# A change to a kernel

A Trainium2 kernel in Tile. Each change is traced through the code before it is run; then its result is given, and at the end why.

## The inputs

From the reference program:

~~~python
D_MODEL = 1024
BATCH = 1
SEQ = 512
DEPTH = 1
A_HEADS = 8
A_LAT = 128
A_HEAD_DIM = 64
IDX_HEADS = 8
IDX_DIM = 64
TOPK_MAX = 256
B_HEADS = 8
B_KV_HEADS = 2
B_HEAD_DIM = 64
WINDOW = 128
BLOCK = 128
N_BUCKETS = 32
MAX_DISTANCE = 128
N_BIAS_HEADS = A_HEADS + B_HEADS
N_GROUPS = 4
EXPERTS_PER_GROUP = 8
N_EXPERTS = N_GROUPS * EXPERTS_PER_GROUP
EXPERT_TOPK = 2
D_EXPERT = 256
ALPHA = (2 * DEPTH) ** 0.25
BETA = (8 * DEPTH) ** -0.25
LN_EPS = 1e-5
RMS_EPS = 1e-6
IN_WIDTHS = (A_HEADS * A_LAT, A_LAT, IDX_HEADS * IDX_DIM, IDX_DIM, IDX_HEADS,
             B_HEADS * B_HEAD_DIM, B_KV_HEADS * B_HEAD_DIM, B_KV_HEADS * B_HEAD_DIM, D_MODEL, D_MODEL)
IN_WIDTH = (A_HEADS * A_LAT + A_LAT + IDX_HEADS * IDX_DIM + IDX_DIM + IDX_HEADS
            + B_HEADS * B_HEAD_DIM + 2 * B_KV_HEADS * B_HEAD_DIM + 2 * D_MODEL)
kernel_name = "hybrid_dsa_swa_sink_hmoe_deepnorm"
_drawn_inputs = setup_inputs
def setup_inputs(seed: int = 0) -> dict:
    key = jax.random.key(seed)
    ks = jax.random.split(key, 20)
    f32 = jnp.float32
    def nrm(k, shape, scale):
        return jax.random.normal(k, shape, f32) * scale
    a_width = A_HEADS * A_HEAD_DIM
    b_width = B_HEADS * B_HEAD_DIM
    return {
        "x": nrm(ks[0], (BATCH, SEQ, D_MODEL), 1.0),
        "w_in": nrm(ks[1], (DEPTH, D_MODEL, IN_WIDTH), D_MODEL ** -0.5),
        "kv_norm_g": 1.0 + nrm(ks[2], (DEPTH, A_LAT), 0.02),
        "w_uv": nrm(ks[3], (DEPTH, A_HEADS, A_LAT, A_HEAD_DIM), A_LAT ** -0.5),
        "w_branch_a": nrm(ks[4], (DEPTH, a_width, D_MODEL), a_width ** -0.5),
        "sinks": nrm(ks[5], (DEPTH, B_HEADS), 0.5),
        "w_branch_b": nrm(ks[6], (DEPTH, b_width, D_MODEL), b_width ** -0.5),
        "w_out": nrm(ks[7], (DEPTH, D_MODEL, D_MODEL), BETA * D_MODEL ** -0.5),
        "rel_bias": nrm(ks[8], (N_BUCKETS, N_BIAS_HEADS), 0.5),
        "ln1_g": 1.0 + nrm(ks[9], (DEPTH, D_MODEL), 0.02),
        "ln1_b": nrm(ks[10], (DEPTH, D_MODEL), 0.02),
        "w_group": nrm(ks[11], (DEPTH, D_MODEL, N_GROUPS), D_MODEL ** -0.5),
        "b_group": nrm(ks[12], (DEPTH, N_GROUPS), 0.01),
        "w_router": nrm(ks[13], (DEPTH, D_MODEL, N_EXPERTS), D_MODEL ** -0.5),
        "b_router": nrm(ks[14], (DEPTH, N_EXPERTS), 0.01),
        "w_gate": nrm(ks[15], (DEPTH, N_EXPERTS, D_MODEL, D_EXPERT), D_MODEL ** -0.5),
        "w_up": nrm(ks[16], (DEPTH, N_EXPERTS, D_MODEL, D_EXPERT), D_MODEL ** -0.5),
        "w_down": nrm(ks[17], (DEPTH, N_EXPERTS, D_EXPERT, D_MODEL), BETA * D_EXPERT ** -0.5),
        "ln2_g": 1.0 + nrm(ks[18], (DEPTH, D_MODEL), 0.02),
        "ln2_b": nrm(ks[19], (DEPTH, D_MODEL), 0.02),
    }
def setup_inputs(seed=0):
    import zlib
    import numpy as np
    out = dict(_drawn_inputs(seed))
    spreads = {}
    factors = {'kv_norm_g': 8.0,
     'sinks': 161.165,
     'b_group': 18.506,
     'b_router': 23.113,
     'ln2_g': 24.559,
     'ln2_b': 24.033,
     'w_branch_b': 3.843}
    for name, (base, spread) in spreads.items():
        noise = np.random.default_rng([zlib.crc32(name.encode()), seed]).standard_normal(out[name].shape)
        drawn = base * np.exp(spread * noise) if base else spread * noise
        out[name] = __import__('jax').numpy.asarray(drawn.astype(out[name].dtype))
    for name, factor in factors.items():
        out[name] = (out[name] * factor).astype(out[name].dtype)
    return out
~~~

## The kernel

This version passes the check below. Parts that the changes do not touch are left out, as marked.

~~~python
import functools
import math
from contextlib import ExitStack
import concourse.bass as bass
import concourse.tile as tile
from concourse import mybir
from concourse.masks import make_identity
from concourse._compat import with_exitstack
F32 = mybir.dt.float32
F32R = mybir.dt.float32r
BF16 = mybir.dt.bfloat16
I32 = mybir.dt.int32
AF = mybir.ActivationFunctionType
ALU = mybir.AluOpType
AX = mybir.AxisListType
PSUM = bass.MemoryType.PSUM
DRAM = bass.MemoryType.DRAM
P = 128
D = 1024
T = 512
NB = 4
KC = 8
NE = 32
CAP = 64
NEG = -float(2.0 ** 100)
GONE = -3.0e38
ALPHA = 2.0 ** 0.25
LN_EPS = 1e-5
RMS_EPS = 1e-6
PAGES = 20
WARM = 14
OV_AT = 8
LOOP_AT = 15
PRE = [3, 6]
WO_PRE = {9: 8, 15: 16}
ORDER = ["k", "i0", "i1", "i2", "i3", "t0", "t1", "t2", "t3", "K", "b0", "g0", "b1", "g1", "b2", "g2", "b3", "g3",
         "q0", "q1", "q2", "q3", "g4", "q4", "g5", "q5", "g6", "q6", "g7", "q7"] + [f"g{i}" for i in range(8, 16)]
TILES = [n for n in ORDER if n[0] != "t"]
SWA_AT = "g3"
DSA_FILL = (1, 1)
@with_exitstack
def block_kernel(ctx: ExitStack, tc: tile.TileContext, xT, x, w_tm, w_in, w_uv, w_br, w_out, relb, oh,
                 kv_g, sinks, ln1_g, ln1_b, ln1_t, w_rt, b_rt, w_up, w_dn, ln2_g, ln2_b, out):
    nc = tc.nc
    const = ctx.enter_context(tc.tile_pool(name="const", bufs=1))
    dram = ctx.enter_context(tc.tile_pool(name="dram", bufs=1, space=DRAM))
    psum = ctx.enter_context(tc.tile_pool(name="psum", bufs=1, space=PSUM))
    small = ctx.enter_context(tc.tile_pool(name="small", bufs=4))
    pages = ctx.enter_context(tc.tile_pool(name="pages", bufs=1))
    def bank(tag, bufs):
        return psum.tile([P, 512], F32, name=tag, tag=tag, bufs=bufs)
    def mm_bank():
        return bank("mm", 2)
    def qk_bank():
        return bank("qk", 2)
    def tr_bank():
        return bank("tr", 2)
    def pv_bank():
        return bank("pv", 2)
    def page(dt, name):
        return pages.tile([P, 2048], dt, name=name, tag="pg", bufs=PAGES)
    def temp(dt, name, tag="ms"):
        return pages.tile([P, 512], dt, name=name, tag=tag, bufs={"ms": 4, "lg": 6, "pt": 6}[tag])
    def bcast(src, n):
        return bass.AP(tensor=src.tensor, offset=src.offset, ap=[[0, P], [1, n]])
    def split(raw, hi, lo):
        nc.scalar.activation(hi, raw, AF.Copy)
        nc.vector.tensor_sub(lo, raw, hi.bitcast(F32))
    def mm3(o, a, b, start, stop):
        nc.tensor.matmul(o, a[0], b[0], start=start, stop=False)
        nc.tensor.matmul(o, a[0], b[1], start=False, stop=False)
        nc.tensor.matmul(o, a[1], b[0], start=False, stop=stop)
    raws, tiles = {}, {}
    at = {"load": 0, "split": 0}
    def w_load_upto(n):
        while at["load"] < min(n, len(TILES) // 2):
            i = at["load"]
            raws[i] = page(F32, "wraw")
            if i == 0:
                nc.sync.dma_start(raws[i][:, 0:1024], w_in[i][:, 0:1024])
            else:
                nc.sync.dma_start(raws[i], w_in[i])
            at["load"] += 1
    def w_split_upto(n):
        while at["split"] < min(n, len(TILES)):
            i = at["split"]
            w_load_upto(i // 2 + 1)
            hl = page(F32R, "whl")
            split(raws[i // 2][:, (i % 2) * 1024:(i % 2 + 1) * 1024], hl[:, 0:1024], hl[:, 1024:2048])
            v = hl.rearrange("p (s k c) -> p s k c", s=2, k=KC)
            tiles[i] = (v[:, 0], v[:, 1])
            at["split"] += 1
# ... lines 93 to 118 left out
    def fill(n):
        for _ in range(n):
            done.add(next(steps, None))
    def need(name):
        while name not in done:
            fill(1)
    iot = const.tile([P, T], F32, name="iot")
    nc.gpsimd.iota(iot, pattern=[[1, T]], base=1, channel_multiplier=0, allow_small_or_imprecise_dtypes=True)
    part1 = const.tile([P, 1], F32, name="part1")
    nc.gpsimd.iota(part1, pattern=[[0, 1]], base=1, channel_multiplier=1, allow_small_or_imprecise_dtypes=True)
    before = const.tile([P, P], BF16, name="before")
    nc.vector.tensor_scalar(before, iot[:, 0:P], part1, None, op0=ALU.is_gt)
    ones = const.tile([P, P], BF16, name="ones")
    nc.vector.memset(ones, 1.0)
    rank4 = const.tile([P, 4], F32, name="rank4")
    nc.vector.tensor_scalar(rank4, iot[:, 0:4], -1.0, 5.0, op0=ALU.mult, op1=ALU.add)
    info = const.tile([P, NB, 16, 5], BF16, name="info")
# ... lines 136 to 138 left out
    ident = const.tile([P, P], F32, name="ident")
    make_identity(nc, ident)
    identr = const.tile([P, P], F32R, name="identr")
    nc.vector.tensor_copy(identr, ident)
    tri = const.tile([P, P], F32, name="tri")
    nc.gpsimd.memset(tri, 0.0)
    nc.gpsimd.affine_select(out=tri, in_=tri, pattern=[[-1, P]], compare_op=ALU.is_ge, fill=NEG, base=0,
                            channel_multiplier=1)
    warm = temp(BF16, "warm")
    nc.vector.memset(warm, 0.0)
    relx = small.tile([33, 16], F32, name="relx", bufs=1)
# ... lines 150 to 152 left out
    dra = dram.tile([8, 640], F32, name="dra")
    drb = dram.tile([8, 384], F32, name="drb")
    ska = dram.tile([8, P, 256], F32, name="ska")
    skb = dram.tile([8, P, 512], F32, name="skb")
# ... lines 157 to 178 left out
    kvg = const.tile([P, P], F32, name="kvg")
    nc.sync.dma_start(kvg, bcast(kv_g, P))
    snk = const.tile([P, 8], F32, name="snk")
    nc.sync.dma_start(snk, bcast(sinks, 8))
    tmraw = page(F32, "tmraw")
    nc.sync.dma_start(tmraw, w_tm)
    pgV = page(F32, "pgV")
    ckv = pgV[:, 0:512].rearrange("p (b c) -> p b c", b=NB)
    vb = pgV[:, 512:1024].rearrange("p (b c) -> p b c", b=NB)
    widx = const.tile([P, NB, 8], F32, name="widx")
    def stack_heads(src_ps, n, scale, h, dst):
        for s in range(2):
            t = dst[(2 * h + s) // 4][:, ((2 * h + s) % 4) * T:((2 * h + s) % 4) * T + n]
            src = src_ps[s * 64:(s + 1) * 64, :n]
            nc.scalar.activation(t[0:64], src, AF.Copy, scale=scale)
            nc.vector.scalar_tensor_tensor(t[64:128], src, scale, t[0:64].bitcast(F32), op0=ALU.mult,
                                           op1=ALU.subtract)
    def stack_keys(src, t, s):
        a, b = (slice(z * 64, (z + 1) * 64) for z in (s, 1 - s))
        nc.scalar.activation(t[a, 0], src, AF.Copy)
        nc.vector.tensor_sub(t[a, 1], src, t[a, 0].bitcast(F32))
        nc.sync.dma_start(t[b].bitcast(F32), t[a].bitcast(F32))
    pgA = page(F32R, "pgA")
    pgB = page(F32R, "pgB")
    kidx = pgA[:, 0:1024].rearrange("p (s t) -> p s t", s=2)
    ckvT = pgB[:, 0:1024].rearrange("p (s t) -> p s t", s=2)
    ckh = pgB[:, 1024:1536].rearrange("p (b c) -> p b c", b=NB)
    ckl = pgB[:, 1536:2048].rearrange("p (b c) -> p b c", b=NB)
    msk = {3: pgA[:, 1024:1536], 2: pgA[:, 1536:1920], 1: const.tile([P, 256], F32R, name="msk1")}
    wT = temp(F32, "wT")
    tmh = page(F32R, "tmh")
    tml = page(F32R, "tml")
    tmhv = tmh.rearrange("p (k c) -> p k c", k=KC)
    tmlv = tml.rearrange("p (k c) -> p k c", k=KC)
    qs = [page(F32R, "qs") for _ in range(2)]
    raw_kv = temp(F32, "rawkv", "lg")
    ms4 = small.tile([P, NB], F32, name="ms4", bufs=1)
    def post_k(_, ps):
        stack_keys(ps[0:64], kidx, 0)
        nc.scalar.activation(wT[64:72], ps[64:72], AF.Copy, scale=8.0 ** -0.5)
    def post_t(b, ps):
        nc.scalar.activation(raw_kv[:, b * P:(b + 1) * P], ps[:, 0:128], AF.Copy)
        nc.scalar.activation(vb[:, b], ps[:, 128:256], AF.Copy)
        sq = small.tile([P, P], F32, name="sq", bufs=1)
        nc.scalar.activation(sq, raw_kv[:, b * P:(b + 1) * P], AF.Square, accum_out=ms4[:, b:b + 1])
    post["k"] = post_k
    post["i"] = lambda i, ps: stack_heads(ps, 384, 1.0, i, qs)
    post["t"] = post_t
    need("k")
    for a, n, h in ((0, 512, 0), (512, 128, 0), (640, 384, 8)):
        pr = qk_bank()
        nc.tensor.matmul(pr[0:8, 0:n], relx[:, h:h + 8], ohp[0:33, a:a + n], start=True, stop=True)
        nc.vector.tensor_copy(rows[0:8, a:a + n], pr[0:8, 0:n])
    nc.gpsimd.dma_start(dra, rows[0:8, 0:640])
    nc.gpsimd.dma_start(drb, rows[0:8, 640:1024])
    need("i0")
    tp = tr_bank()
    for b in range(NB):
        nc.tensor.transpose(tp[:, b * 8:b * 8 + 8], wT[64:72, b * P:(b + 1) * P], ident[64:72, 64:72])
    nc.vector.tensor_copy(widx, tp[:, 0:32].rearrange("p (b h) -> p b h", b=NB))
    pgS = page(F32, "pgS")
    score = {1: pgS[:, 0:256], 2: pgS[:, 256:640], 3: pgS[:, 640:1152]}
    def index_score(b, h):
        n = (b + 1) * P
# ... lines 243 to 247 left out
        nc.tensor.matmul(ps[:, :n], lh, kidx[:, 1, :n], start=False, stop=True)
        rl = temp(F32, "rl")
        nc.scalar.activation(rl[:, :n], ps[:, :n], AF.Relu, scale=0.125)
        if h == 0:
# ... lines 252 to 265 left out
    def topk_steps():
        for b in range(1, NB):
            acc = score[b]
            for r in range(16):
                mx = small.tile([P, 8], F32, name="mx8")
                nc.vector.max(out=mx, in_=acc)
                yield 1
                nc.vector.match_replace(out=acc, in_to_replace=mx, in_values=acc, imm_value=GONE)
                yield 1
            nc.vector.tensor_scalar(msk[b], acc, -2.0e38, NEG, op0=ALU.is_gt, op1=ALU.mult)
            yield 1
    tk = topk_steps()
    def topk(n):
        for _ in range(n):
            next(tk, 0)
    def spread(n, row, cols, sk):
        per = 2048 // n
        t = [page(F32, "bias") for _ in range(8 // per)]
        nc.scalar.dma_start(sk, bass.AP(tensor=row.tensor, offset=row.offset + P - 1,
                                        ap=[[cols, 8], [-1, P], [1, n]]))
        for j, pg in enumerate(t):
            nc.scalar.dma_start(pg.rearrange("p (h n) -> p h n", h=per),
                                sk[j * per:(j + 1) * per].rearrange("h p n -> p h n"))
        return [t[h // per][:, (h % per) * n:(h % per + 1) * n] for h in range(8)]
    tgs = []
    def post_g(i, ps):
        if i % 4 == 0:
            tgs.append(page(F32, "tg"))
        c = (i % 4) * T
        nc.scalar.activation(tgs[i // 4][:, c:c + T], ps, AF.Tanh, scale=0.5)
    kbs = []
    def post_K(_, ps):
        pgK = page(F32R, "pgK")
        for g in range(2):
            t = pgK[:, g * 1024:(g + 1) * 1024].rearrange("p (s t) -> p s t", s=2)
            stack_keys(ps[g * 64:(g + 1) * 64], t, g)
            kbs.append(t)
    qb = []
    def post_b(i, ps):
        if i % 2 == 0:
            qb.append(page(F32R, "qb"))
        stack_heads(ps, T, 0.125, i, qb)
# ... lines 308 to 312 left out
    for b in range(NB):
        nc.vector.scalar_tensor_tensor(ckv[:, b], raw_kv[:, b * P:(b + 1) * P], ms4[:, b:b + 1], kvg, op0=ALU.mult,
                                       op1=ALU.mult)
        topk(2)
    fill(4)
    tp = tr_bank()
    for b in range(NB):
        nc.tensor.transpose(tp[:, b * P:(b + 1) * P], ckv[:, b], ident)
    nc.scalar.activation(ckvT[:, 0], tp, AF.Copy)
    nc.vector.tensor_sub(ckvT[:, 1], tp, ckvT[:, 0].bitcast(F32))
    tb_bias = spread(256, drb, 384, ska)
    while SWA_AT not in done:
        fill(1)
        topk(1)
    ybh = page(F32R, "ybh").rearrange("p (i t) -> p i t", i=4)
    ybl = page(F32R, "ybl").rearrange("p (i t) -> p i t", i=4)
    def swa_logits(b):
        n = P if b == 0 else 2 * P
        per = 512 // n
        m8 = small.tile([P, 8], F32, name="m8")
        Ls = []
        for c in range(8 // per):
            psq = qk_bank()
            L = temp(F32, "Lb", "lg")
            for ii in range(per):
                h = c * per + ii
                o = psq[:, ii * n:(ii + 1) * n]
                lh = qb[h // 4][:, (h % 4) * T + b * P:(h % 4) * T + (b + 1) * P]
                ks = slice((b + 1) * P - n, (b + 1) * P)
                nc.tensor.matmul(o, lh, kbs[h // 4][:, 0, ks], start=True, stop=False)
                nc.tensor.matmul(o, lh, kbs[h // 4][:, 1, ks], start=False, stop=True)
            for ii in range(per):
                h = c * per + ii
                Ls.append(L[:, ii * n:(ii + 1) * n])
                nc.vector.tensor_tensor_reduce(Ls[h], psq[:, ii * n:(ii + 1) * n], tb_bias[h][:, 256 - n:], 1.0,
                                               snk[:, h:h + 1], ALU.add, ALU.max, m8[:, h:h + 1])
            fill(1)
            topk(1)
        return Ls, m8
    def swa_probs(b, Ls, m8):
        s8 = small.tile([P, 8], F32, name="s8a")
        nm = small.tile([P, 8], F32, name="nm")
        nc.vector.tensor_scalar(nm, m8, -1.0, None, op0=ALU.mult)
        se = small.tile([P, 8], F32, name="se")
        nc.vector.tensor_add(se, nm, snk)
        for h in range(8):
            nc.scalar.activation(Ls[h], Ls[h], AF.Exp, bias=nm[:, h:h + 1], accum_out=s8[:, h:h + 1])
        nc.scalar.activation(se, se, AF.Exp)
        nc.vector.tensor_add(s8, s8, se)
        nc.vector.reciprocal(s8, s8)
        for h in range(8):
            nc.scalar.activation(Ls[h], Ls[h], AF.Copy, scale=s8[:, h:h + 1])
    def swa_out(b, Ls):
        n = P if b == 0 else 2 * P
        py = pv_bank()
        parts = [(s, g) for s in range(n // P) for g in range(2)]
        pts = {}
        def turn(s, g):
            tp = tr_bank()
            for i in range(4):
                nc.tensor.transpose(tp[:, i * P:(i + 1) * P], Ls[g * 4 + i][:, s * P:(s + 1) * P], ident)
            pt = temp(F32, "ptb", "pt")
            if g == 0:
                nc.scalar.activation(pt, tp, AF.Copy)
            else:
                nc.vector.tensor_copy(pt, tp)
            pts[s, g] = pt
        turn(*parts[0])
        for x in range(len(parts)):
            if x + 1 < len(parts):
                turn(*parts[x + 1])
            fill(1)
# ... lines 385 to 393 left out
    def post_q(h, o):
        if h % 2 == 0:
            ql[h // 2] = page(F32R, "ql").rearrange("p (h s t) -> p h s t", h=2, s=2)
        t = ql[h // 2][:, h % 2]
        nc.scalar.activation(t[:, 0], o, AF.Copy, scale=sc)
        nc.vector.scalar_tensor_tensor(t[:, 1], o, sc, t[:, 0].bitcast(F32), op0=ALU.mult, op1=ALU.subtract)
    post["q"] = post_q
    lg = {0: swa_logits(0)}
    swa_probs(0, *lg[0])
    for b in range(NB):
        if b + 1 < NB:
            lg[b + 1] = swa_logits(b + 1)
            swa_probs(b + 1, *lg[b + 1])
        fill(1)
        topk(2)
        swa_out(b, lg.pop(b)[0])
    topk(200)
    ta_bias = spread(512, dra, 640, skb)
    yah = page(F32R, "yah").rearrange("p (i t) -> p i t", i=4)
    yal = page(F32R, "yal").rearrange("p (i t) -> p i t", i=4)
    split(ckv, ckh, ckl)
    def dsa_logits(h):
        t = ql[h // 2][:, h % 2]
        La, Lb_, Lc = (temp(F32, "La", "lg") for _ in range(3))
        Ls = {0: La[:, 0:128], 1: La[:, 128:384], 2: Lb_[:, 0:384], 3: Lc}
        m4 = small.tile([P, 4], F32, name="ma4")
        for b in range(NB):
            n = (b + 1) * P
            c0 = P if b == 1 else 0
            if b != 1:
                psq = qk_bank()
            o = psq[:, c0:c0 + n]
            tq = slice(b * P, (b + 1) * P)
            nc.tensor.matmul(o, t[:, 0, tq], ckvT[:, 0, :n], start=True, stop=False)
            nc.tensor.matmul(o, t[:, 0, tq], ckvT[:, 1, :n], start=False, stop=False)
            if b:
                nc.tensor.matmul(o, identr, msk[b], start=False, stop=False)
            nc.tensor.matmul(o, t[:, 1, tq], ckvT[:, 0, :n], start=False, stop=True)
            nc.vector.tensor_tensor_reduce(Ls[b], o, ta_bias[h][:, T - n:], 1.0, -3.0e38, ALU.add, ALU.max,
                                           m4[:, b:b + 1])
            if b:
                fill(DSA_FILL[0])
        s4 = small.tile([P, 4], F32, name="sa4")
        nm = small.tile([P, 4], F32, name="nma")
        nc.vector.tensor_scalar(nm, m4, -1.0, None, op0=ALU.mult)
        for b in range(NB):
            nc.scalar.activation(Ls[b], Ls[b], AF.Exp, bias=nm[:, b:b + 1], accum_out=s4[:, b:b + 1])
        nc.vector.reciprocal(s4, s4)
        for b in range(NB):
            if b < 2:
                nc.vector.tensor_scalar(Ls[b], Ls[b], s4[:, b:b + 1], None, op0=ALU.mult)
            else:
                nc.scalar.activation(Ls[b], Ls[b], AF.Copy, scale=s4[:, b:b + 1])
        return Ls
    wuv = pgV[:, 1024:1536].rearrange("p (h d) -> p h d", h=8)
    nc.scalar.dma_start(wuv, w_uv.rearrange("p (h d) -> p h d", h=8))
    oTs = {}
    def dsa_out(h, Ls):
        po = pv_bank()
        grps = ((0,), (1,), (2, 3))
        pts = {}
        def turn(g):
            tp = tr_bank()
            w = 0
            for s in g:
                for b in range(s, NB):
                    nc.tensor.transpose(tp[:, w:w + P], Ls[b][:, s * P:(s + 1) * P], ident)
                    w += P
            ph, pl = temp(F32R, "ptah", "pt"), temp(F32R, "ptal", "pt")
            nc.scalar.activation(ph[:, :w], tp[:, :w], AF.Copy)
            nc.vector.tensor_sub(pl[:, :w], tp[:, :w], ph[:, :w].bitcast(F32))
            pts[g] = (ph, pl)
        turn(grps[0])
        for x in range(3):
# ... lines 468 to 472 left out
            for s in grps[x]:
                n = (NB - s) * P
                mm3(po[:, s * P:], (ckh[:, s], ckl[:, s]), (ph[:, c:c + n], pl[:, c:c + n]), s == 0, s == 3)
                c += n
        oT = temp(F32, "oT")
        nc.scalar.activation(oT, po, AF.Copy)
        oTs[h] = oT
    def dsa_up(i):
        pu = pv_bank()
        for s in range(2):
            nc.tensor.matmul(pu[s * 64:(s + 1) * 64], wuv[:, 2 * i + s], oTs[2 * i + s], start=True, stop=True)
        nc.scalar.activation(yah[:, i], pu, AF.Copy)
        nc.vector.tensor_sub(yal[:, i], pu, yah[:, i].bitcast(F32))
    need("q0")
    lg = {0: dsa_logits(0)}
    for h in range(8):
        if h + 1 < 8:
            need(f"q{h + 1}")
            lg[h + 1] = dsa_logits(h + 1)
        if h and h % 2 == 0:
            dsa_up(h // 2 - 1)
        dsa_out(h, lg.pop(h))
    fill(2)
    dsa_up(3)
# ... lines 497 to 500 left out
    def br_prep(j):
        if j < 8:
            if j % 2 == 0:
                braws[j // 2] = page(F32, "braw")
                nc.sync.dma_start(braws[j // 2], w_br[j // 2])
            bhl = page(F32R, "bhl")
            split(braws[j // 2][:, (j % 2) * 1024:(j % 2 + 1) * 1024], bhl[:, 0:1024], bhl[:, 1024:2048])
            bhls[j] = bhl.rearrange("p (z s k c) -> p z s k c", z=2, s=2, k=4)
    woraw = {}
    def wo_load(i):
        woraw[i] = page(F32, "woraw")
        nc.sync.dma_start(woraw[i], w_out[i])
    def wo_prep(i):
        hi, lo = page(F32R, "woh"), page(F32R, "wol")
        raw = woraw.pop(i)
        for z in range(2):
            c = slice(z * 1024, (z + 1) * 1024)
            split(raw[:, c], hi[:, c], lo[:, c])
        for k in range(KC):
            wo[i, k] = (hi[:, k * 256:(k + 1) * 256], lo[:, k * 256:(k + 1) * 256])
# ... lines 521 to 525 left out
    def load_pieces(n):
        for e, q in pieces[loaded["n"]:n]:
            t = page(F32, "wexp")
            if q < 2:
                nc.sync.dma_start(t, w_up[e, q])
                ups.setdefault(e, []).append(t)
            else:
                nc.sync.dma_start(t, w_dn[e])
                dns[e] = t
        loaded["n"] = max(n, loaded["n"])
    sel = const.tile([P, NB, NE], BF16, name="sel")
    wts = const.tile([P, NB, NE], F32, name="wts")
    key = const.tile([P, NB, NE], F32, name="key")
    lgt = const.tile([P, NB, 36], F32, name="lgt")
    lgm = const.tile([P, NB, NE], F32, name="lgm")
    tops = const.tile([P, 2, NB], F32, name="tops")
    wrt = const.tile([P, KC, 36], F32, name="wrt")
    nc.sync.dma_start(wrt, w_rt.rearrange("p (k c) -> p k c", k=KC))
    ln1c = const.tile([P, 2, KC], F32, name="ln1c")
    nc.sync.dma_start(ln1c, ln1_t.rearrange("p (z k) -> p z k", z=2))
    cst = const.tile([P, 2, 36], F32, name="cst")
    def route_consts():
        brt = temp(F32, "brt")[:, 0:36]
        nc.sync.dma_start(brt, bcast(b_rt, 36))
        bw = temp(F32, "bw")[:, 0:KC * 36].rearrange("p (k c) -> p k c", k=KC)
        nc.vector.tensor_tensor(bw, wrt, ln1c[:, 1, :, None].to_broadcast([P, KC, 36]), ALU.mult)
        nc.vector.tensor_tensor(wrt, wrt, ln1c[:, 0, :, None].to_broadcast([P, KC, 36]), ALU.mult)
        one = temp(F32, "one")[:, 0:P]
        nc.vector.memset(one, 1.0)
        pc = qk_bank()
        for z, w_ in enumerate((wrt, bw)):
            for k in range(KC):
                nc.tensor.matmul(pc[:, z * 36:(z + 1) * 36], one, w_[:, k], start=(k == 0), stop=(k == KC - 1))
        nc.vector.tensor_copy(cst[:, 0], pc[:, 0:36])
        nc.vector.tensor_add(cst[:, 1], pc[:, 36:72], brt)
# ... lines 561 to 601 left out
    def stats(z, st, q):
        nc.vector.bn_stats(st[:, q], z[:, q * T:(q + 1) * T])
    def deviation(st, eps):
        mv = small.tile([P, 2], F32, name="mv")
        nc.vector.bn_aggr(mv, st)
        rs = small.tile([P, 1], F32, name="rs")
        nc.vector.tensor_scalar(rs, mv[:, 1:2], eps, None, op0=ALU.add)
        nc.scalar.activation(rs, rs, AF.Sqrt)
        nc.vector.reciprocal(rs, rs)
        return mv, rs
    def normalise(z, mv, rs):
        sh = small.tile([P, 1], F32, name="sh")
        nc.vector.scalar_tensor_tensor(sh, mv[:, 0:1], -1.0, rs, op0=ALU.mult, op1=ALU.mult)
        nc.scalar.activation(z, z, AF.Identity, scale=rs, bias=sh)
    def scale_shift(z, mv, rs, g, shared=False):
        for q in range(2):
            c = slice(q * T, (q + 1) * T)
            e = nc.gpsimd if shared and q else nc.vector
            if shared:
                e.tensor_mul(z[:, c], z[:, c], g[:, c])
                e.tensor_add(z[:, c], z[:, c], g[:, D + q * T:D + (q + 1) * T])
            else:
                e.scalar_tensor_tensor(z[:, c], z[:, c], mv[:, 0:1], g[:, c], op0=ALU.subtract, op1=ALU.mult)
                e.scalar_tensor_tensor(z[:, c], z[:, c], rs, g[:, D + q * T:D + (q + 1) * T], op0=ALU.mult,
                                       op1=ALU.add)
    plg = qk_bank()[:, 0:NB * 36].rearrange("p (b c) -> p b c", b=NB)
    xts = {}
    def router_turn(b, q):
        tp = tr_bank()
        for k in range(2):
            c = (q * 2 + k) * P
            nc.tensor.transpose(tp[:, k * P:(k + 1) * P], acc[b][:, c:c + P], ident)
        xt = temp(F32, "x1T")
        nc.scalar.activation(xt[:, 0:256], tp[:, 0:256], AF.Copy)
        xts[b, q] = xt
    def router_part(b, q):
        xt = xts.pop((b, q))
        for k in range(2):
            nc.tensor.matmul(plg[:, b], xt[:, k * P:(k + 1) * P], wrt[:, q * 2 + k],
                             start=(b == 0 and q == 0 and k == 0), stop=(q == 3 and k == 1), skip_group_check=True)
    def route(b, mv, rs):
        r = small.tile([P, 4], F32, name="rr", bufs=2)
        nc.vector.tensor_scalar(r[:, 0:1], mv[:, 0:1], -1.0, None, op0=ALU.mult)
        lg = lgt[:, b]
        nc.vector.scalar_tensor_tensor(lg, cst[:, 0], r[:, 0:1], plg[:, b], op0=ALU.mult, op1=ALU.add)
        nc.vector.scalar_tensor_tensor(lg, lg, rs, cst[:, 1], op0=ALU.mult, op1=ALU.add)
        gm = tops[:, 0, b:b + 1]
        nc.vector.tensor_reduce(gm, lg[:, 0:4], axis=AX.X, op=ALU.max)
        gv = small.tile([P, 4], F32, name="gv", bufs=2)
        nc.vector.scalar_tensor_tensor(gv, lg[:, 0:4], gm, rank4, op0=ALU.is_equal, op1=ALU.mult)
        nc.vector.tensor_reduce(r[:, 1:2], gv, axis=AX.X, op=ALU.max)
        nc.vector.tensor_scalar(gv, gv, r[:, 1:2], NEG, op0=ALU.is_lt, op1=ALU.mult)
        nc.vector.tensor_tensor(lgm[:, b].rearrange("p (g e) -> p g e", g=4),
                                lg[:, 4:36].rearrange("p (g e) -> p g e", g=4),
                                gv[:, :, None].to_broadcast([P, 4, 8]), ALU.add)
        mx = small.tile([P, 16], F32, name="mx16", bufs=2)
# ... lines 658 to 660 left out
        s32 = small.tile([P, NE], F32, name="s32", bufs=2)
# ... lines 662 to 664 left out
    def queue(b):
        pp = qk_bank()
        for bb in range(b):
            nc.tensor.matmul(pp[:, 0:NE], ones, sel[:, bb], start=(bb == 0), stop=False)
        nc.tensor.matmul(pp[:, 0:NE], before, sel[:, b], start=(b == 0), stop=True)
        nc.vector.scalar_tensor_tensor(key[:, b], pp[:, 0:NE], 1.0, sel[:, b], op0=ALU.add, op1=ALU.mult)
    def route_weights():
        eg = small.tile([P, NB, 4], F32, name="eg", bufs=1)
        nc.vector.tensor_tensor(eg, lgt[:, :, 0:4], tops[:, 0, :, None].to_broadcast([P, NB, 4]), ALU.subtract)
        nc.scalar.activation(eg, eg, AF.Exp)
        nc.vector.tensor_tensor(wts, lgm, tops[:, 1, :, None].to_broadcast([P, NB, NE]), ALU.subtract)
        nc.scalar.activation(wts, wts, AF.Exp)
        r = small.tile([P, 2, NB], F32, name="wr", bufs=1)
# ... lines 678 to 681 left out
        nc.vector.reciprocal(r[:, 0], r[:, 0])
        nc.vector.tensor_tensor(wts, wts, r[:, 0, :, None].to_broadcast([P, NB, NE]), ALU.mult)
        wp = small.tile([P, NB, 16], F32, name="wp", bufs=1)
        nc.vector.tensor_add(wp, wts[:, :, 0:16], wts[:, :, 16:32])
# ... lines 686 to 689 left out
    tok = const.tile([P, 16], F32, name="tok")
    wsl = const.tile([P, 16], F32, name="wsl")
    idx = const.tile([P, 16], I32, name="idx")
    def slots(i0, i1):
        pi = qk_bank()
        for i in range(i0, i1):
            G = temp(BF16, "G")[:, 0:T].rearrange("p (b s) -> p b s", b=NB)
            kv = key.rearrange("p b (s e) -> p b s e", s=2)[:, :, :, i:i + 1]
            nc.vector.tensor_tensor(G.rearrange("p b (s c) -> p b s c", s=2),
                                    iot[:, None, None, 0:CAP].to_broadcast([P, NB, 2, CAP]),
                                    kv.to_broadcast([P, NB, 2, CAP]), ALU.is_equal)
            for b in range(NB):
                nc.tensor.matmul(pi[:, i * 8:i * 8 + 5], G[:, b], info[:, b, i], start=(b == 0), stop=(b == NB - 1))
        v = small.tile([P, 16, 8], F32, name="sl", bufs=1)
# ... lines 704 to 710 left out
    x1d = dram.tile([T, D], F32, name="x1d")
    first = {0: [pv_bank(), pv_bank()]}
    def places_of(i, b):
        G = temp(F32, "G1")[:, 0:P]
        kv = key[:, b].rearrange("p (s e) -> p s e", s=2)[:, :, i:i + 1]
        nc.vector.tensor_tensor(G.rearrange("p (s c) -> p s c", s=2), iot[:, None, 0:CAP].to_broadcast([P, 2, CAP]),
                                kv.to_broadcast([P, 2, CAP]), ALU.is_equal)
        return G
    def first_gather(i, b):
        G = places_of(i, b)
        for k in range(KC):
            nc.tensor.matmul(first[i][k // 4][:, (k % 4) * P:(k % 4 + 1) * P], acc[b][:, k * P:(k + 1) * P], G,
                             start=(b == 0 and k % 4 == 0), stop=(b == NB - 1 and k % 4 == 3), skip_group_check=True)
    sts = [small.tile([P, 2, 6], F32, name="st") for _ in range(NB)]
    def normed(b):
        mv, rs = deviation(sts[b], LN_EPS)
        route(b, mv, rs)
        normalise(acc[b], mv, rs)
        scale_shift(acc[b], mv, rs, g1, True)
        nc.gpsimd.dma_start(x1d[b * P:(b + 1) * P], acc[b])
    units = [(q, b) for q in range(2) for b in range(NB)] + [(q, b) for b in range(NB) for q in (2, 3)]
    due = {}
    def later(n, f, *args):
        due.setdefault(n, []).append((f, args))
    for n in range(len(units) + 6):
        if n < len(units):
            q, b = units[n]
            if n in (4, 6):
# ... lines 739 to 757 left out
        for f, args in due.pop(n, ()):
            f(*args)
        if n == len(units) + 2:
            first[1] = [mm_bank(), mm_bank()]
            for b in range(3):
                first_gather(1, b)
    first_gather(1, 3)
    def gather(ix, m=P):
        pg = page(F32, "xg")
        nc.gpsimd.memset(pg[:, 0:D], 0.0)
        nc.gpsimd.indirect_dma_start(out=pg[0:m, 0:D], out_offset=None, in_=x1d[:, :],
                                     in_offset=bass.IndirectOffsetOnAxis(ap=ix, axis=0),
                                     bounds_check=T - 1, oob_is_err=False)
        return pg
    def evac_x(banks, o):
        r = []
        for q in range(2):
            c = o[:, q * T:(q + 1) * T]
            nc.scalar.activation(c, banks[q], AF.Copy)
            r += [c[:, k * P:(k + 1) * P] for k in range(4)]
        return r
    def transposed(pg):
        banks = []
        for q in range(2):
            tp = tr_bank()
            for k in range(4):
                c = (q * 4 + k) * P
                nc.tensor.transpose(tp[:, k * P:(k + 1) * P], pg[:, c:c + P], ident)
            banks.append(tp)
        return evac_x(banks, pg[:, D:2 * D])
    def run(parts, n):
        for _ in range(n):
            if parts:
                parts.pop(0)()
    def up_proj(xt, up, ph=None, parts=()):
        n = len(up)
        m = n * CAP
        ph = ph or mm_bank()
        for k in range(KC):
            for s in range(n):
                nc.tensor.matmul(ph[s * 64:(s + 1) * 64], xt[k][:, s * 64:(s + 1) * 64],
                                 up[s][k // 4][:, (k % 4) * T:(k % 4 + 1) * T], start=(k == 0), stop=(k == KC - 1))
            if k >= 2:
                run(parts, 1)
        h = temp(F32, "h")
        nc.scalar.activation(h[:m, 0:256], ph[:m, 0:256], AF.Silu)
        nc.vector.tensor_mul(h[:m, 0:256], h[:m, 0:256], ph[:m, 256:512])
        return h
    def turn_hidden(h, n, parts=()):
        m = n * CAP
        tp = tr_bank()
        for f in range(2):
            nc.tensor.transpose(tp[:, f * m:(f + 1) * m], h[:m, f * P:(f + 1) * P], ident[:m, :m])
        hT = temp(F32, "hT")
        nc.scalar.activation(hT[:, 0:2 * m], tp[:, 0:2 * m], AF.Copy)
        run(parts, KC)
        return hT
    def down_half(hT, dn, hf):
        m = len(dn) * CAP
        py = pv_bank()
        for f in range(2):
            for s in range(len(dn)):
                c = f * m + s * 64
                nc.tensor.matmul(py[s * 64:(s + 1) * 64], hT[:, c:c + 64],
                                 dn[s][:, f * D + hf * T:f * D + (hf + 1) * T], start=(f == 0), stop=(f == 1))
        return py[:m]
    def down_proj(h, dn, w_, parts=()):
        m = len(dn) * CAP
        hT = turn_hidden(h, len(dn), parts)
        r = []
        for hf in range(2):
            py = down_half(hT, dn, hf)
            yh_, yl_ = temp(F32R, "yh", ("lg", "pt")[hf]), temp(F32R, "yl", ("lg", "pt")[hf])
            nc.scalar.activation(yh_[:m], py, AF.Copy, scale=w_)
            nc.vector.scalar_tensor_tensor(yl_[:m], py, w_, yh_[:m].bitcast(F32), op0=ALU.mult, op1=ALU.subtract)
            r.append((yh_[:m], yl_[:m]))
        return r
    def places(tk_, m):
        ct = temp(F32R, "ct", "pt")
        nc.vector.tensor_scalar(ct[:m], iot[:m], tk_, None, op0=ALU.is_equal)
        return ct[:m]
    def combine(ct, y):
        def part(hf, b):
            pc = qk_bank()
            for z in range(2):
                nc.tensor.matmul(pc, ct[:, b * P:(b + 1) * P], y[hf][z], start=(z == 0), stop=(z == 1))
            a = acc[b][:, hf * T:(hf + 1) * T]
            nc.vector.tensor_add(a, a, pc)
        return [functools.partial(part, hf, b) for hf in range(2) for b in range(NB)]
    cnt = const.tile([P, NE], F32, name="cnt")
    ovt = const.tile([P, NE], F32, name="ovt")
    ovi = const.tile([P, NE], F32, name="ovi")
    ovk = const.tile([P, 4, NB], F32, name="ovk")
    novi = const.tile([P, 1], I32, name="novi")
    jc = const.tile([P, 1], F32, name="jc")
    tv = const.tile([P, NB, 2], F32, name="tv")
    for b in range(NB):
        nc.vector.tensor_scalar(tv[:, b, 0:1], part1, float(b * P), None, op0=ALU.add)
    nc.vector.memset(tv[:, :, 1:2], 1.0)
    nc.vector.memset(jc, 1.0)
    def overflow_tiles():
        pn = mm_bank()
        for b in range(NB):
            nc.tensor.matmul(pn[:, 0:NE], ones, sel[:, b], start=(b == 0), stop=(b == NB - 1))
        nc.vector.tensor_copy(cnt, pn[:, 0:NE])
        nc.vector.tensor_scalar(ovt, cnt, float(CAP), None, op0=ALU.is_gt)
        for m in range(2, T // CAP):
            nc.vector.scalar_tensor_tensor(ovt, cnt, float(m * CAP), ovt, op0=ALU.is_gt, op1=ALU.add)
        with nc.allow_low_precision("small whole numbers"):
            nc.vector.tensor_reduce(novi, ovt, axis=AX.X, op=ALU.add)
        o = small.tile([P, NE], F32, name="ov", bufs=1)
        nc.vector.memset(o, 1.0)
        nc.vector.tensor_tensor_scan(ovi, o, ovt, 0.0, op0=ALU.mult, op1=ALU.add)
        nc.vector.tensor_sub(o, ovi, ovt)
        nc.vector.tensor_scalar(o, o, float(CAP), -float(CAP), op0=ALU.mult, op1=ALU.add)
        g = small.tile([P, NB, NE], F32, name="ovg", bufs=1)
        nc.vector.tensor_tensor(g, key, o[:, None, :].to_broadcast([P, NB, NE]), ALU.add)
        nc.vector.scalar_tensor_tensor(g, key, float(CAP), g, op0=ALU.is_gt, op1=ALU.mult)
        nc.vector.tensor_reduce(ovk[:, 0], g, axis=AX.X, op=ALU.max)
        nc.vector.tensor_reduce(ovk[:, 1], g, axis=AX.X, op=ALU.add)
        nc.vector.tensor_sub(ovk[:, 1], ovk[:, 1], ovk[:, 0])
        w2 = small.tile([P, NB, NE], F32, name="ovw", bufs=1)
        for z in range(2):
            nc.vector.tensor_tensor(w2, g, ovk[:, z, :, None].to_broadcast([P, NB, NE]), ALU.is_equal)
            nc.vector.tensor_mul(w2, w2, wts)
            nc.vector.tensor_reduce(ovk[:, 2 + z], w2, axis=AX.X, op=ALU.add)
    def overflow_tile(j):
        o = small.tile([P, NE], F32, name="ov", bufs=1)
        nc.vector.tensor_scalar(o, ovi, j, None, op0=ALU.is_le)
        ef = small.tile([P, 1], F32, name="ef", bufs=1)
        nc.vector.tensor_reduce(ef, o, axis=AX.X, op=ALU.add)
        ei = small.tile([P, 1], I32, name="ei", bufs=1)
        nc.vector.tensor_scalar(ei, ef, float(NE - 1), None, op0=ALU.min)
        er = nc.values_load(ei[0:1, 0:1], engines=[mybir.EngineType.SP], min_val=0, max_val=NE - 1)
        jt = small.tile([P, 1], F32, name="jt", bufs=1)
        if isinstance(j, float):
            nc.vector.memset(jt, j * CAP)
        else:
            nc.vector.tensor_scalar(jt, j, float(CAP), None, op0=ALU.mult)
        kk = small.tile([P, 2, NB], F32, name="ovkk", bufs=1)
        nc.vector.tensor_scalar(kk, ovk[:, 0:2], jt, None, op0=ALU.subtract)
        og, ow = (temp(F32, "og").rearrange("p (z b c) -> p z b c", z=2, b=NB) for _ in range(2))
        nc.vector.tensor_tensor(og, iot[:, None, None, 0:CAP].to_broadcast([P, 2, NB, CAP]),
                                kk[:, :, :, None].to_broadcast([P, 2, NB, CAP]), ALU.is_equal)
        nc.vector.tensor_tensor(ow, og, ovk[:, 2:4, :, None].to_broadcast([P, 2, NB, CAP]), ALU.mult)
        so = small.tile([P, 3], F32, name="ovs", bufs=1)
        for c, m_ in enumerate((og, ow)):
            po = mm_bank()
            for b in range(NB):
                for z in range(2):
                    nc.tensor.matmul(po[0:CAP, 0:2], m_[:, z, b], tv[:, b], start=(b == 0 and z == 0),
                                     stop=(b == NB - 1 and z == 1))
            nc.vector.tensor_copy(so[0:CAP, c:c + 1], po[0:CAP, c:c + 1])
        nc.vector.tensor_scalar(so[0:CAP, 2:3], so[0:CAP, 0:1], 0.0, 4096.0, op0=ALU.is_equal, op1=ALU.mult)
        io = small.tile([P, 1], I32, name="ovi_", bufs=1)
        nc.vector.scalar_tensor_tensor(io[0:CAP], so[0:CAP, 0:1], -1.0, so[0:CAP, 2:3], op0=ALU.add, op1=ALU.add)
        pg = gather(io[0:CAP, 0:1], CAP)
        up = [page(F32, "wup") for _ in range(2)]
        dn = page(F32, "wdn")
        for q in range(2):
            nc.sync.dma_start(up[q], w_up[bass.ds(er, 1), q].rearrange("o p n -> (o p) n"))
        nc.sync.dma_start(dn, w_dn[bass.ds(er, 1)].rearrange("o p n -> (o p) n"))
        return pg, [up], [dn], so[0:CAP, 0:1], so[0:CAP, 1:2]
    xg0 = page(F32, "xg0")
    xt = {i: evac_x(first[i], xg0[:, i * D:(i + 1) * D]) for i in range(2)}
# ... lines 923 to 927 left out
    def stage(w):
        if w == "ov":
            jobs[w] = overflow_tile(0.0)
        else:
            pg = None
            load_pieces(6 * w + 6)
            if w >= 2:
                pg = gather(idx[:, w:w + 1])
            es = (w, w + 16)
            jobs[w] = (pg, [ups[e] for e in es], [dns[e] for e in es], tok[:, w:w + 1], wsl[:, w:w + 1])
    for w in work[:2]:
        stage(w)
    slots(2, 4)
    stage(work[2])
    late = []
    for n, w in enumerate(work):
        if n % 2 == 0 and 4 + n < 16:
            slots(4 + n, 6 + n)
        if n == 2:
            overflow_tiles()
        if n + 3 < len(work):
            stage(work[n + 3])
        if n + 3 == len(work):
            g2 = page(F32, "ln2")
            nc.sync.dma_start(g2[:, 0:D], bcast(ln2_g, D))
            nc.sync.dma_start(g2[:, D:2 * D], bcast(ln2_b, D))
        if w == LOOP_AT:
            nov = nc.values_load(novi[0:1, 0:1], min_val=0, max_val=15)
            with tc.For_i(1, nov, 1):
                pg, up, dn, tk_, w_ = overflow_tile(jc)
                y = down_proj(up_proj(transposed(pg), up), dn, w_)
                run(combine(places(tk_, CAP), y), 8)
                nc.vector.tensor_scalar(jc, jc, 1.0, None, op0=ALU.add)
        pg, up, dn, tk_, w_ = jobs.pop(w)
        h = up_proj(xt.pop(w), up, None if n else pv_bank(), late)
        if n + 1 < len(work):
            ct = places(tk_, len(up) * CAP)
            if work[n + 1] not in xt:
                xt[work[n + 1]] = transposed(jobs[work[n + 1]][0])
            late = combine(ct, down_proj(h, dn, w_, late))
    run(late, 8)
    zs = page(F32, "zs")
    pz = [qk_bank() for _ in range(2)]
    for b in range(NB):
        G = places_of(15, b)
        for hf in range(2):
            nc.tensor.matmul(pz[hf], G, acc[b][:, hf * T:(hf + 1) * T], start=(b == 0), stop=(b == NB - 1))
    for hf in range(2):
        nc.scalar.activation(zs[:, hf * T:(hf + 1) * T], pz[hf], AF.Copy)
    ins = small.tile([P, 2, NB, 2], F32, name="ins", bufs=1)
    k15 = key.rearrange("p b (s e) -> p b s e", s=2)[:, :, :, 15]
    nc.vector.tensor_scalar(ins[:, 0], k15, float(CAP), None, op0=ALU.is_le)
    nc.vector.scalar_tensor_tensor(ins[:, 0], k15, 0.0, ins[:, 0], op0=ALU.is_gt, op1=ALU.mult)
    nc.vector.tensor_reduce(ins[:, 1, :, 0], ins[:, 0], axis=AX.X, op=ALU.add)
    nc.vector.tensor_scalar(ins[:, 1, :, 1], tv[:, :, 0], -1.0, None, op0=ALU.add)
    idl = small.tile([P, NB], I32, name="idl", bufs=1)
    nc.vector.scalar_tensor_tensor(idl, ins[:, 1, :, 0], 4096.0, ins[:, 1, :, 1], op0=ALU.mult, op1=ALU.add)
    def store(rows, ix):
        nc.gpsimd.indirect_dma_start(out=out[:, :], out_offset=bass.IndirectOffsetOnAxis(ap=ix, axis=0), in_=rows,
                                     in_offset=None, bounds_check=T - 1, oob_is_err=False)
    def finish(z, ix, shared):
        st = small.tile([P, 2, 6], F32, name="st")
        for q in range(2):
            stats(z, st, q)
        mv, rs = deviation(st, LN_EPS / ALPHA ** 2)
        if shared:
            normalise(z, mv, rs)
        scale_shift(z, mv, rs, g2, shared)
        store(z, ix)
    hT = turn_hidden(h, 2)
    for hf in range(2):
        z = zs[:, hf * T:(hf + 1) * T]
        nc.vector.scalar_tensor_tensor(z, down_half(hT, dn, hf), w_, z, op0=ALU.mult, op1=ALU.add)
    for b in range(NB):
        finish(acc[b], idl[:, b:b + 1], True)
    finish(zs[:, 0:D], idx[:, 15:16], False)
def _buckets(dist):
    import numpy as np
    n = np.maximum(dist, 0)
    nf = np.maximum(n, 1).astype(np.float32)
    large = 16 + (np.log(nf / np.float32(16)) / np.float32(math.log(8.0)) * np.float32(16)).astype(np.int32)
    return np.where(n < 16, n, np.minimum(large, 31))
def _layout(i):
    import numpy as np
# ... lines 1012 to 1017 left out
    def cols(a, n):
        return w[:, a:a + n]
    r["w_tm"] = c(np.concatenate([cols(1024, P), cols(2376, P)], 1).reshape(KC, P, 256)
                  .transpose(1, 0, 2)).reshape(P, KC * 256)
    at = {"i": 1152, "b": 1736, "q": 0, "K": 2248}
    def tile_cols(n):
        if n == "k":
            return np.concatenate([cols(1664, 64)] + [cols(1728, 8)] * 8, 1)
        j = int(n[1:] or 0)
        return cols(2504 + j % 2 * D + j // 2 * P, P) if n[0] == "g" else cols(at[n[0]] + j * P, P)
    tl = [tile_cols(n) for n in TILES]
    tl = np.stack(tl).reshape(17, 2, KC, P, P)
# ... lines 1030 to 1052 left out
    r["b_rt"] = c(np.concatenate([i["b_group"][0], i["b_router"][0]]))
    up = np.stack([i["w_gate"][0], i["w_up"][0]], 2).reshape(NE, 2, 4, P, 512)
    r["w_up"] = c(up.transpose(0, 1, 3, 2, 4)).reshape(NE, 2, P, 2048)
    r["w_dn"] = c(i["w_down"][0].reshape(NE, 2, P, D).transpose(0, 2, 1, 3)).reshape(NE, P, 2048)
    return r
_INS = ["xT", "x", "w_tm", "w_in", "w_uv", "w_br", "w_out", "relb", "oh", "kv_g", "sinks", "ln1_g", "ln1_b", "ln1_t",
        "w_rt", "b_rt", "w_up", "w_dn", "ln2_g", "ln2_b"]
def kernel(**inputs):
# ... lines 1061 to 1067 left out
    for name in _INS:
        a = laid[name]
        arrays[f"in_{name}_dram"] = a
        args.append(nc.dram_tensor(f"in_{name}_dram", a.shape, mybir.dt.from_np(a.dtype), kind="ExternalInput").ap())
    args.append(nc.dram_tensor("out_0_dram", (T, D), F32, kind="ExternalOutput").ap())
    with _tile.TileContext(nc) as tc:
        block_kernel(tc, *args)
    r = _run(nc, [arrays], core_ids=[0])
    return r.results[0]["out_0_dram"].reshape(1, T, D)
~~~

## The check

Each version is built for the chip and then run in the instruction-level simulator with its race detector on. The run must end, and the outputs must be finite and agree with the reference within bounds. A version can fail by a data race, a semaphore race, a deadlock, NaN or inf, wrong values, a read of memory that it has not written, or a refusal by the build. The simulator fills memory that was never written with NaN and refuses most reads of bytes that still belong to an earlier tile. Tile gives a tile its slot at its first write; tiles of one tag take their slots in the order in which the code first writes them, while other ready work may be reordered; a deadlock over slots is found when the kernel is built.

## Change 1, to the kernel above

~~~diff
--- before.py
+++ after.py
@@ -60,7 +60,7 @@
     def page(dt, name):
         return pages.tile([P, 2048], dt, name=name, tag="pg", bufs=PAGES)
     def temp(dt, name, tag="ms"):
-        return pages.tile([P, 512], dt, name=name, tag=tag, bufs={"ms": 4, "lg": 6, "pt": 6}[tag])
+        return pages.tile([P, 512], dt, name=name, tag=tag, bufs={"ms": 4, "pt": 5}[tag])
     def bcast(src, n):
         return bass.AP(tensor=src.tensor, offset=src.offset, ap=[[0, P], [1, n]])
     def split(raw, hi, lo):
@@ -204,14 +204,14 @@
     ckvT = pgB[:, 0:1024].rearrange("p (s t) -> p s t", s=2)
     ckh = pgB[:, 1024:1536].rearrange("p (b c) -> p b c", b=NB)
     ckl = pgB[:, 1536:2048].rearrange("p (b c) -> p b c", b=NB)
-    msk = {3: pgA[:, 1024:1536], 2: pgA[:, 1536:1920], 1: const.tile([P, 256], F32R, name="msk1")}
+    msk = {3: pgA[:, 1024:1536], 2: pgA[:, 1536:1920], 1: pgA[:, 0:256]}
     wT = temp(F32, "wT")
     tmh = page(F32R, "tmh")
     tml = page(F32R, "tml")
     tmhv = tmh.rearrange("p (k c) -> p k c", k=KC)
     tmlv = tml.rearrange("p (k c) -> p k c", k=KC)
     qs = [page(F32R, "qs") for _ in range(2)]
-    raw_kv = temp(F32, "rawkv", "lg")
+    raw_kv = pgV[:, 1536:2048]
     ms4 = small.tile([P, NB], F32, name="ms4", bufs=1)
     def post_k(_, ps):
         stack_keys(ps[0:64], kidx, 0)
@@ -219,7 +219,7 @@
     def post_t(b, ps):
         nc.scalar.activation(raw_kv[:, b * P:(b + 1) * P], ps[:, 0:128], AF.Copy)
         nc.scalar.activation(vb[:, b], ps[:, 128:256], AF.Copy)
-        sq = small.tile([P, P], F32, name="sq", bufs=1)
+        sq = temp(F32, "sq")[:, 0:P]
         nc.scalar.activation(sq, raw_kv[:, b * P:(b + 1) * P], AF.Square, accum_out=ms4[:, b:b + 1])
     post["k"] = post_k
     post["i"] = lambda i, ps: stack_heads(ps, 384, 1.0, i, qs)
@@ -331,9 +331,10 @@
         per = 512 // n
         m8 = small.tile([P, 8], F32, name="m8")
         Ls = []
+        pgL = page(F32, "Lb")
         for c in range(8 // per):
             psq = qk_bank()
-            L = temp(F32, "Lb", "lg")
+            L = pgL[:, c * 512:(c + 1) * 512]
             for ii in range(per):
                 h = c * per + ii
                 o = psq[:, ii * n:(ii + 1) * n]
@@ -414,8 +415,8 @@
     split(ckv, ckh, ckl)
     def dsa_logits(h):
         t = ql[h // 2][:, h % 2]
-        La, Lb_, Lc = (temp(F32, "La", "lg") for _ in range(3))
-        Ls = {0: La[:, 0:128], 1: La[:, 128:384], 2: Lb_[:, 0:384], 3: Lc}
+        pgL = page(F32, "La")
+        Ls = {0: pgL[:, 0:128], 1: pgL[:, 128:384], 2: pgL[:, 512:896], 3: pgL[:, 1024:1536]}
         m4 = small.tile([P, 4], F32, name="ma4")
         for b in range(NB):
             n = (b + 1) * P
@@ -827,7 +828,7 @@
         r = []
         for hf in range(2):
             py = down_half(hT, dn, hf)
-            yh_, yl_ = temp(F32R, "yh", ("lg", "pt")[hf]), temp(F32R, "yl", ("lg", "pt")[hf])
+            yh_, yl_ = temp(F32R, "yh", "pt"), temp(F32R, "yl", "pt")
             nc.scalar.activation(yh_[:m], py, AF.Copy, scale=w_)
             nc.vector.scalar_tensor_tensor(yl_[:m], py, w_, yh_[:m].bitcast(F32), op0=ALU.mult, op1=ALU.subtract)
             r.append((yh_[:m], yl_[:m]))
@@ -870,13 +871,12 @@
         nc.vector.tensor_tensor_scan(ovi, o, ovt, 0.0, op0=ALU.mult, op1=ALU.add)
         nc.vector.tensor_sub(o, ovi, ovt)
         nc.vector.tensor_scalar(o, o, float(CAP), -float(CAP), op0=ALU.mult, op1=ALU.add)
-        g = small.tile([P, NB, NE], F32, name="ovg", bufs=1)
+        g, w2 = (temp(F32, "ovg")[:, 0:NB * NE].rearrange("p (b e) -> p b e", b=NB) for _ in range(2))
         nc.vector.tensor_tensor(g, key, o[:, None, :].to_broadcast([P, NB, NE]), ALU.add)
         nc.vector.scalar_tensor_tensor(g, key, float(CAP), g, op0=ALU.is_gt, op1=ALU.mult)
         nc.vector.tensor_reduce(ovk[:, 0], g, axis=AX.X, op=ALU.max)
         nc.vector.tensor_reduce(ovk[:, 1], g, axis=AX.X, op=ALU.add)
         nc.vector.tensor_sub(ovk[:, 1], ovk[:, 1], ovk[:, 0])
-        w2 = small.tile([P, NB, NE], F32, name="ovw", bufs=1)
         for z in range(2):
             nc.vector.tensor_tensor(w2, g, ovk[:, z, :, None].to_broadcast([P, NB, NE]), ALU.is_equal)
             nc.vector.tensor_mul(w2, w2, wts)
~~~

### Trace

1. The hunks, in the diff's order.
- `temp`: tag `lg` (6 slots of 2 KiB) is gone, and `pt` goes from 6 slots to 5.
- `msk[1]`: moves from its own const tile to `pgA[:, 0:256]`, inside the bytes of `kidx`.
- `raw_kv`: moves from `lg` to `pgV[:, 1536:2048]`.
- `sq`: moves from `small` to tag `ms` (4 slots).
- `swa_logits`: one `pg` page per block replaces 2 or 4 `lg` tiles.
- `dsa_logits`: one `pg` page per head replaces three `lg` tiles.
- `down_proj`: all four of `yh`/`yl` use `pt`; before, the pair of hf = 0 used `lg`.
- `overflow_tiles`: `g` and `w2` move to `ms`.

2. Mask 1. `kidx` is `pgA[:, 0:1024]`, and half s = 0 covers columns 0 to 511, so the mask overwrites keys 0 to 255 of the high half. Does an `index_score` read `kidx` after that write? The write is yield 33 of `topk_steps` (16 rounds of two yields, then the mask). The printed `topk(2)` loop reaches yield 8, and `swa_logits` and the `SWA_AT` loop add more later. The calls of `index_score` are in left-out lines. A read traced earlier gives a WAR dependency on overlapping bytes of one tile, which Tile orders. The printed text shows no read of `kidx` after line 312. The shape [P, 256] in F32R equals the former const tile, and `matmul(o, identr, msk[b], ...)` reads exactly n = 256. No fault is shown.

3. `raw_kv`. `pgV` holds `ckv` in 0:512, `vb` in 512:1024 and `wuv` in 1024:1536, so 1536:2048 is disjoint from all three. `post_t` writes all four 128-column pieces before `scalar_tensor_tensor(ckv[:, b], raw_kv...)` reads them. Both sides are F32. The first write of `pgV` is still in `post_t`, two instructions away from `vb`. This closes.

4. `sq`. ScalarE writes [P, 128] and nothing reads it, so its slot frees after the Square. Could it wait for ever in `ms`? `wT` holds a slot up to the transposes after `need("i0")`, `warm` holds one for its own matmuls, and each `rl` is consumed by the scoring. At most two of the four slots are held long, leaving room for `sq`. This closes as far as the printed lines go.

5. `swa_logits`. For b = 0, n = 128, per = 4 and there are two chunks: columns 0:1024. For b = 1..3, n = 256, per = 2 and there are four chunks: c = 3 gives 1536:2048, the end of the page. Every element of each `Ls[h]` is written by `tensor_tensor_reduce` before Exp. Two pages are live at once (`lg[b + 1]` and `lg[b]`).

6. `dsa_logits`. The slices are 0:128, 128:384, 512:896 and 1024:1536. They are disjoint, with widths 128, 256, 384 and 512, matching n. Two pages are again live. Page pressure in this phase, after SWA, comes from `pgV`, `pgA`, `pgB`, the `tg` and `ql` pages, `ybh`, `ybl`, `yah`, `yal`, two bias pages (per = 4) and two `La`, among others. `ql` pages appear with the q tiles and are released as heads finish, while the weight stream needs raw and `whl` pages beside them. Since `stream` is left out, the exact peak cannot be formed; tightness is noted, not a finding.

7. `pt` in the attention phases. `swa_out` has two `ptb` live: `turn(x + 1)` comes before the use of x. `dsa_out` has two pairs, `ptah`/`ptal` for x and for x + 1, so 4 of 5. Each new pair waits only for readers traced earlier. This closes.

8. `pt` in an ordinary expert step. Let step n−1 leave `ct'`, `yh0'`, `yl0'`, `yh1'`, `yl1'`: five tiles, all five slots, read by the eight closures in `late`. In step n, `up_proj(..., late)` runs one part for each k = 2..7, six parts. The order is `for hf in range(2) for b in range(NB)`, so parts 0 to 3 finish with `yh0'` and `yl0'`. `places` then takes one freed slot. `turn_hidden` does `run(parts, KC)`, which traces parts 6 and 7 and frees `ct'`, `yh1'`, `yl1'`. The new `yh`/`yl` pairs take the four other slots: 1 + 4 = 5. Every wait is for an instruction traced earlier, so five slots exactly suffice here.

9. `pt` at the loop. The question is what `late` holds when `if w == LOOP_AT` is reached. That test stands before `h = up_proj(xt.pop(w), up, ..., late)`. The preceding step ended with `late = combine(ct, down_proj(h, dn, w_, late))`, giving eight parts, none of which has been traced. Lines building `work` are left out, but the tail uses `places_of(15, b)`, `idx[:, 15:16]` and the last `h`, `dn`, `w_` for expert pair 15, so w = 15 is the last entry and has a predecessor. At this point `ct'` and four y tiles have been written and have readers only after the loop. Live slots: 5 of 5.

10. Inside `tc.For_i(1, nov, 1)` the body calls `down_proj(up_proj(transposed(pg), up), dn, w_)`. Its first `nc.scalar.activation(yh_[:m], py, AF.Copy, scale=w_)` writes a new `pt` tile. It needs a slot, but the five are released only by the matmuls of `combine`, traced in `up_proj` after the loop and finished by `run(late, 8)`. The loop body must be placed before those later instructions, so the allocation waits for instructions that follow the loop. The cycle closes irrespective of the runtime value of `nov`, because slots are given at the build.

11. Test of this count against the passing code. Before, `pt` held `ct'`, `yh1'`, `yl1'` (3), and the loop added `yh1`, `yl1`, `ct` (3): six of six. `lg` held two and the loop added two: four of six. The old sizes just fit the crossing of the loop. Now the crossing needs 5 + 5 = 10 slots against 5, so the shortage is no off-by-one matter.

12. `overflow_tiles`. `g` and `w2` are [P, 128] views of two `ms` tiles. `g` is written before it is read and `w2` in each z before use. Their readers all follow within the function, and the closures in `late` hold no `ms` tile. All operands are SBUF F32 on VectorE. This closes.

13. Space. Removed are 6 × 2 KiB of `lg`, one 2 KiB `pt` slot, the 1 KiB `msk1`, and the `small` tiles `sq`, `ovg` and `ovw`. `PAGES` stays 20. Nothing grows, so there is no space refusal.

14. Weighing. The certain fault is the slot deadlock over tag `pt` at the `For_i` of `LOOP_AT`: five pending tiles fill the tag before a body that wants five more. Page pressure in the DSA phase (step 6) is only possible and would take the same form. The mask over `kidx` shows no fault. The forecast is that the build finds a deadlock.

Verdict before the run: it deadlocks (chance of passing: 4 in 100).

### Result

The version deadlocked.

~~~text
DeadlockException: Deadlock detected!
Tile yh_5827 (needed by I-5724, BassTileLoopBlock from kernel.py::956) is waiting for a slot of tag 'pt' of pool 'pages' (bufs=5); all of that tag's slots are held by ct_5665, yh_5697, yh_5706, yl_5698, yl_5707.
If the tiles on a line above must be live at the same time, raise bufs= for their tag or give some of them another tag.
  line 1073, in kernel: with _tile.TileContext(nc) as tc:
~~~

## Trying a fix

Steps 9 and 10 found it: yh_5827 is the loop's first y tile, needed by loop block I-5724; ct_5665, yh_5697, yl_5698, yh_5706 and yl_5707 are the pending five. Finishing `late` before the loop frees them without restoring `lg` or adding slots.

~~~diff
--- before.py
+++ after.py
@@ -953,4 +953,5 @@
             nc.sync.dma_start(g2[:, D:2 * D], bcast(ln2_b, D))
         if w == LOOP_AT:
+            run(late, 8)
             nov = nc.values_load(novi[0:1, 0:1], min_val=0, max_val=15)
             with tc.For_i(1, nov, 1):
~~~

The eight parts are traced before the loop, so all five holders have their last reads there. The body then writes four y tiles and one `ct`: five of five. `run` empties `late` in place, so its later calls add nothing twice. No space is added. The remaining risk is a fault hidden behind the deadlock, chiefly mask 1 over `kidx`, whose last read may stand in left-out lines. Chance of passing: 85 in 100.

The patched version passed the check.

The run confirms the forecast: draining `late` before the loop cures the deadlock, and no second fault showed under the check; the patched version was not run on a chip. The other hunks stay, though no run tested any of them alone. Given up is the interleaving of six of the last eight combine parts with the `up_proj` that follows the loop; the other two were traced after it by `run(late, 8)`. The printed code has one `For_i`, so no other place needs this mending.

## Why change 1 failed

The message itself gives the rule that decides the case: a tile waits while all slots of its tag are held. That the holders' last readers come after the loop is read from the code. Before the change, the hf = 0 pair was in `lg`, so neither `lg` nor `pt` ran out at the crossing.

On a chip. The build stops while the instructions are being ordered, so no program exists and nothing reaches a chip.

The trace in hindsight. The forecast was right, and steps 9 and 10 decided it. Step 11's counts against the old tags hold.

Step 3 is false in "two instructions away from `vb`". In `post_t` the write of `vb[:, b]` is the very next instruction after that of `raw_kv`. Nothing depended on it.

Step 9 is false in "have readers only after the loop" for the two `yh` tiles: the `scalar_tensor_tensor` that writes each `yl_` reads its `yh_` before the loop. The count of five stands, because the last readers of all five tiles come after the loop.

Step 2 rested on unseen calls of `index_score`, step 4 partly on unseen uses of `warm` and `rl`, step 6 on `stream`, step 7 on unseen lines of `dsa_out`, and step 9 on the unseen `work` list. The patched version keeps these edits, so the mask over `kidx` and the page pressure left open in step 6 did no harm under this check.

To carry over. When tiles move into one tag or its `bufs` shrinks, count at each `For_i` the tiles whose last readers are deferred past the loop, and add the tiles that the body writes under that tag. Code that steadies at exactly `bufs` in straight line can still deadlock there.
